# A change to a kernel

A Trainium2 kernel in Tile. Each change is traced through the code before it is run; then its result is given, and at the end why.

## The inputs

From the reference program:

~~~python
D_MODEL = 2048
BATCH = 1
SEQ = 256
DEPTH = 1
MEM_LEN = 256
MLA_HEADS = 8
Q_LORA = 512
KV_LORA = 512
QK_NOPE = 128
QK_ROPE = 64
V_HEAD = 128
ROPE_THETA = 10000.0
MLA_OUT = MLA_HEADS * V_HEAD
CONV_WIDTH = 1024
CONV_K = 3
X_HEADS = 4
X_HEAD_DIM = 256
X_WIDTH = X_HEADS * X_HEAD_DIM
D_FF = 5632
FFN_CONV_K = 3
N_BRANCH = 3
Q_BLOCK = 128
EPS = 1e-6
SPLITS = (Q_LORA, KV_LORA, QK_ROPE, CONV_WIDTH, CONV_WIDTH, CONV_WIDTH, X_WIDTH, N_BRANCH * D_MODEL)
IN_COLS = Q_LORA + KV_LORA + QK_ROPE + 3 * CONV_WIDTH + X_WIDTH + N_BRANCH * D_MODEL
kernel_name = "hybrid_mla_shortconv_memxattn_convffn_encoder"
_drawn_inputs = setup_inputs
def setup_inputs(seed: int = 0) -> dict:
    key = jax.random.key(seed)
    ks = jax.random.split(key, 24)
    L = DEPTH
    f32 = jnp.float32
    def nrm(k, shape, scale):
        return jax.random.normal(k, shape, f32) * scale
    def gain(k, shape):
        return 1.0 + 0.01 * jax.random.normal(k, shape, f32)
    return {
        "x": nrm(ks[0], (BATCH, SEQ, D_MODEL), 1.0),
        "mem": nrm(ks[1], (BATCH, MEM_LEN, D_MODEL), 1.0),
        "positions": jnp.broadcast_to(jnp.arange(SEQ, dtype=jnp.int32), (BATCH, SEQ)),
        "mix_norm": gain(ks[2], (L, D_MODEL)),
        "w_in": nrm(ks[3], (L, D_MODEL, IN_COLS), D_MODEL ** -0.5),
        "q_norm": gain(ks[4], (L, Q_LORA)),
        "w_uq": nrm(ks[5], (L, Q_LORA, MLA_HEADS * (QK_NOPE + QK_ROPE)), Q_LORA ** -0.5),
        "kv_norm": gain(ks[6], (L, KV_LORA)),
        "w_ukv": nrm(ks[7], (L, KV_LORA, MLA_HEADS * (QK_NOPE + V_HEAD)), KV_LORA ** -0.5),
        "w_o_mla": nrm(ks[8], (L, MLA_OUT, D_MODEL), MLA_OUT ** -0.5),
        "conv_w": nrm(ks[9], (L, CONV_K, CONV_WIDTH), CONV_K ** -0.5),
        "w_out_conv": nrm(ks[10], (L, CONV_WIDTH, D_MODEL), CONV_WIDTH ** -0.5),
        "mem_norm": gain(ks[11], (L, D_MODEL)),
        "w_mem_kv": nrm(ks[12], (L, D_MODEL, 2 * X_WIDTH), D_MODEL ** -0.5),
        "w_o_mem": nrm(ks[13], (L, X_WIDTH, D_MODEL), X_WIDTH ** -0.5),
        "gate_bias": nrm(ks[14], (L, N_BRANCH * D_MODEL), 0.01),
        "w_o": nrm(ks[15], (L, D_MODEL, D_MODEL), D_MODEL ** -0.5),
        "ffn_norm": gain(ks[16], (L, D_MODEL)),
        "w_up": nrm(ks[17], (L, D_MODEL, 2 * D_FF), D_MODEL ** -0.5),
        "ffn_conv_w": nrm(ks[18], (L, FFN_CONV_K, 2 * D_FF), FFN_CONV_K ** -0.5),
        "w_down": nrm(ks[19], (L, D_FF, D_MODEL), D_FF ** -0.5),
        "final_norm": gain(ks[20], (D_MODEL,)),
    }
def setup_inputs(seed=0):
    import zlib
    import numpy as np
    out = dict(_drawn_inputs(seed))
    spreads = {}
    factors = {'mix_norm': 5.858,
     'q_norm': 64.0,
     'kv_norm': 64.0,
     'mem_norm': 64.0,
     'gate_bias': 33.803,
     'ffn_norm': 64.0,
     'final_norm': 32.94}
    for name, (base, spread) in spreads.items():
        noise = np.random.default_rng([zlib.crc32(name.encode()), seed]).standard_normal(out[name].shape)
        drawn = base * np.exp(spread * noise) if base else spread * noise
        out[name] = __import__('jax').numpy.asarray(drawn.astype(out[name].dtype))
    for name, factor in factors.items():
        out[name] = (out[name] * factor).astype(out[name].dtype)
    return out
~~~

## The kernel

This version passes the check below. Parts that the changes do not touch are left out, as marked.

~~~python
import math
from contextlib import ExitStack
import numpy as np
import concourse.bass as bass
import concourse.tile as tile
from concourse import mybir
from concourse._compat import with_exitstack
from concourse.masks import make_identity
F32 = mybir.dt.float32
F32R = mybir.dt.float32r
I32 = mybir.dt.int32
AF = mybir.ActivationFunctionType
ALU = mybir.AluOpType
AX = mybir.AxisListType
PSUM = bass.MemoryType.PSUM
P = 128
D = 2048
T = 256
KC = D // P
QL = 512
HEADS = 8
NOPE = 128
ROPE = 64
VD = 128
CW = 1024
XH = 4
XD = 256
FF = 5632
NFF = FF // P
NG = 2
GF = NFF // NG
EPS = 1e-6
WB = 2048
# ... lines 34 to 41 stand in the diff
NCOLS = _n
def _parts(c, bits, n):
    out = []
    for _ in range(n - 1):
        m, e = math.frexp(c)
        part = math.ldexp(round(math.ldexp(m, bits)), e - bits)
        out.append(part)
        c -= part
    out.append(c)
# ... lines 51 to 64 stand in the diff
    nc = tc.nc
    ctx.enter_context(nc.allow_low_precision(reason="float32r halves hold float32 exactly"))
    const = ctx.enter_context(tc.tile_pool(name="const", bufs=1))
    raws = ctx.enter_context(tc.tile_pool(name="raws", bufs=3))
    his = ctx.enter_context(tc.tile_pool(name="his", bufs=3))
    los = ctx.enter_context(tc.tile_pool(name="los", bufs=2))
    slots = ctx.enter_context(tc.tile_pool(name="slots", bufs=54))
    tmp = ctx.enter_context(tc.tile_pool(name="tmp", bufs=2))
    tiny = ctx.enter_context(tc.tile_pool(name="tiny", bufs=2))
    mmps = ctx.enter_context(tc.tile_pool(name="mmps", bufs=5, space=PSUM))
    atps = ctx.enter_context(tc.tile_pool(name="atps", bufs=3, space=PSUM))
    def f32(ap):
        return ap.bitcast(F32)
    def slot(name, dtype=F32):
        return slots.tile([P, 2 * T], dtype, tag="slot", name=name)
# ... lines 80 to 87 stand in the diff
    def col(name, i=0):
        if name == "fcw":
            return taps[:, i : i + 1]
        c = COLS[name] + i
        return cols[:, c : c + 1]
    ident = const.tile([P, P], F32, name="ident")
    make_identity(nc, ident)
    ones = const.tile([P, P], F32, name="ones")
    nc.gpsimd.memset(ones, 1.0)
    mhalf = const.tile([P, 2], F32, name="mhalf")
    nc.gpsimd.memset(mhalf, -0.5)
    begun = const.tile([P, 2], F32, name="begun")
    nc.scalar.activation(begun, mhalf, AF.Square)
    def load(src, n=WB, pieces=1):
        raw = raws.tile([P, WB], F32, tag="raw", name="raw")
        w = n // pieces
        for i in range(pieces):
            s = slice(i * w, (i + 1) * w)
            nc.sync.dma_start(raw[:, s], src[:, s])
            yield raw
    def halves(raw, n=WB, pieces=1):
        hi = his.tile([P, WB], F32R, tag="hi", name="hi")
        lo = los.tile([P, WB], F32R, tag="lo", name="lo")
        w = n // pieces
        for i in range(pieces):
            s = slice(i * w, (i + 1) * w)
            nc.scalar.activation(hi[:, s], raw[:, s], AF.Copy)
            nc.vector.tensor_tensor(lo[:, s], raw[:, s], f32(hi[:, s]), op=ALU.subtract)
        return hi, lo
    def block(src, n=WB, pieces=1):
        for raw in load(src, n, pieces):
            pass
        return halves(raw, n, pieces)
    def psum(pool=mmps, tag="mm"):
        return pool.tile([P, 2 * T], F32, tag=tag, name="ps")
    def mm(hi, lo, off, xs):
        ps = psum()
        acc(ps, hi, lo, off, xs, True, True)
        return ps
    def acc(ps, hi, lo, off, xs, first, final):
        n = len(xs)
        ks = [slice(off + k * P, off + (k + 1) * P) for k in range(n)]
        whole = n - 1 if final else n
        for k in range(whole):
            nc.tensor.matmul(ps, hi[:, ks[k]], xs[k], start=first and k == 0, stop=False)
        for k in range(n):
            nc.tensor.matmul(ps[:, 0:T], lo[:, ks[k]], xs[k][:, 0:T], start=False, stop=False)
        for k in range(whole, n):
            nc.tensor.matmul(ps, hi[:, ks[k]], xs[k], start=False, stop=True)
    def acc1(ps, hi, lo, off, xs, first, final):
        p1 = ps[:, 0:T]
        n = len(xs)
        for k, x in enumerate(xs):
            s = slice(off + k * P, off + (k + 1) * P)
            start, stop = first and k == 0, final and k == n - 1
            nc.tensor.matmul(p1, hi[:, s], x[:, 0:T], start=start, stop=False)
            nc.tensor.matmul(p1, lo[:, s], x[:, 0:T], start=False, stop=False)
            nc.tensor.matmul(p1, hi[:, s], x[:, T:], start=False, stop=stop)
    def mm1(hi, lo, off, xs):
        ps = psum()
        acc1(ps, hi, lo, off, xs, True, True)
        return ps[:, 0:T]
    def total(ps):
        hl = temp("hl")
        nc.scalar.activation(hl, ps[:, T:], AF.Copy)
        t = temp("t")
        nc.vector.tensor_tensor(t, ps[:, 0:T], hl, op=ALU.add)
        return t
    def split(dst, src, gain=None):
        w = dst.shape[1] // 2
        if gain is None:
            nc.scalar.activation(dst[:, 0:w], src, AF.Copy)
            nc.vector.tensor_tensor(dst[:, w:], src, f32(dst[:, 0:w]), op=ALU.subtract)
        else:
            nc.scalar.activation(dst[:, 0:w], src, AF.Copy, scale=gain)
            nc.vector.scalar_tensor_tensor(
                dst[:, w:], src, gain, f32(dst[:, 0:w]), op0=ALU.mult, op1=ALU.subtract
            )
    def scaled(p1, by, name, gain=None):
        t = temp("t")
        nc.vector.tensor_tensor(t, p1, by, op=ALU.mult)
        d = slot(name, F32R)
        split(d, t, gain)
        return d
    def square_sum(sq, t, first):
        if first:
            nc.scalar.activation(sq, t, AF.Square)
        else:
            s = temp("s")
            nc.scalar.activation(s, t, AF.Square)
            nc.vector.tensor_tensor(sq, sq, s, op=ALU.add)
    def feature_sums(sq):
        ps = atps.tile([P, 2 * T], F32, tag="at", name="psm")
        for h in range(2):
            nc.tensor.matmul(
                ps[:, h : h + 1], sq[:, h * P : (h + 1) * P], ones[:, 0:1], start=True, stop=True
            )
        return ps[:, 0:2]
    def rsqrt(e, name):
        r = const.tile([P, 2], F32, name=name + "r")
        nc.gpsimd.tensor_tensor(r, e, mhalf, op=ALU.pow)
        return r
    def norm_factor(sq, n, name):
        e = tiny.tile([P, 2], F32, tag=name + "e", name=name + "e")
        nc.vector.tensor_scalar(e, feature_sums(sq), 1.0 / n, EPS, op0=ALU.mult, op1=ALU.add)
        return rsqrt(e, name)
    def spread(r, dst=None):
        ps = atps.tile([P, 2 * T], F32, tag="at", name="pss")
        for h in range(2):
            dg = tmp.tile([P, P], F32, tag="dg", name="dg")
            nc.vector.tensor_scalar(dg, ident, r[:, h : h + 1], None, op0=ALU.mult)
            nc.tensor.matmul(ps[:, h * P : (h + 1) * P], ones, dg, start=True, stop=True)
        if dst is None:
            return ps[:, 0:T]
        nc.scalar.activation(dst, ps[:, 0:T], AF.Copy)
        return dst
    class Tokens:
        def __init__(self, src, gain, name):
            self.src, self.gain, self.name = src, gain, name
            self.raw, self.xs, self.sq = [], [], temp("sq")
        def load(self, n):
            i = len(self.raw)
            t = self.raw[-1][0] if i % 2 else slots.tile([P, 2 * T], F32, tag="raw", name="xr", bufs=4)
            o = (i % 2) * T
            nc.sync.dma_start(t[:, o : o + n * T], self.src[:, i * T : (i + n) * T])
            self.raw += [(t, (i + j) % 2) for j in range(n)]
        def split(self, i):
            d = slot(f"{self.name}{i}", F32R)
            split(d, half(*self.raw[i]), col(self.gain, i))
            self.xs.append(d)
    def square(tok, k):
        square_sum(tok.sq, half(*tok.raw[k]), k == 0)
    win = iter(range(a["win"].shape[0]))
    def wblock(pieces=1):
        return block(a["win"][next(win)], pieces=pieces)
    wake = psum(atps, "at")
    for i in range(WAKE):
        nc.tensor.matmul(wake[:, 0:P], ones, ident, start=True, stop=True)
    tok = Tokens(a["xT"], "mix", "h")
    xs = tok.xs
    wl = [load(a["wkv"][b], pieces=4) for b in range(3)]
    for i in range(4):
        raw = next(wl[0])
        tok.load(1)
        wl[0] = wl[0] if i < 3 else raw
    for b in range(1, 3):
        for i in range(4):
            if i % 2 == 0:
                tok.load(2)
            raw = next(wl[b])
        wl[b] = raw
# ... lines 239 to 241 left out
    first = [psum(atps, "at") for _ in range(2)] + [psum() for _ in range(2)]
    for b in range(4):
        raw = wl[b] if b < 3 else next(load(a["wkv"][b]))
        hi, lo = halves(raw, pieces=4)
        for k in range(4 * b, 4 * b + 4):
            tok.split(k)
            for i in range(4):
                acc1(first[i], hi, lo, (4 * (k % 4) + i) * P, [xs[k]], k == 0, k == KC - 1)
            square(tok, k)
    def latent(p1, z, sq, gain, i):
        split(z, p1, col(gain, i))
        square_sum(sq, p1, i == 0)
    mem = Tokens(a["memT"], "mem", "m")
    ms = mem.xs
    zkv = [slot(f"zkv{i}", F32R) for i in range(4)]
    zq = [slot(f"zq{i}", F32R) for i in range(4)]
    kvsq, qsq = temp("sq"), temp("sq")
    for i in range(4):
        latent(first[i][:, 0:T], zkv[i], kvsq, "kvn", i)
    for i in range(4):
        latent(mm1(*wblock(2 if i == 0 else 1), 0, xs), zq[i], qsq, "qn", i)
        if i == 0:
            rs = norm_factor(tok.sq, D, "x")
            rsb = spread(rs, const.tile([P, T], F32, name="rsb"))
            rs2 = const.tile([P, 2], F32, name="rs2")
            nc.vector.tensor_tensor(rs2, rs, rs, op=ALU.mult)
            rs2b = const.tile([P, T], F32, name="rs2b")
            nc.vector.tensor_tensor(rs2b, rsb, rsb, op=ALU.mult)
        for _ in range(2):
            mem.load(2)
        for k in range(4 * i, 4 * i + 4):
            mem.split(k)
            square(mem, k)
    def latent_factor(sq, name, scale):
# ... lines 276 to 279 left out
        nc.vector.tensor_scalar(e, e, EPS, None, op0=ALU.add)
        f = const.tile([P, 2], F32, name=name + "f")
        nc.vector.scalar_tensor_tensor(f, rsqrt(e, name), scale, rs, op0=ALU.mult, op1=ALU.mult)
# ... lines 283 to 294 left out
    def values(src, n, nblk, xs, name):
        ps = [psum() for _ in range(2)]
        for b in range(nblk):
            hi, lo = block(src[n * nblk + b])
            for k in range(4):
# ... lines 300 to 302 left out
                for h in range(2):
                    xh = x[:, h * P : (h + 1) * P]
                    xl = x[:, T + h * P : T + (h + 1) * P]
# ... lines 306 to 308 left out
        vs = []
# ... lines 310 to 316 left out
    fb = const.tile([P, 2 * T], F32, name="fb")
# ... lines 318 to 325 left out
    nc.vector.tensor_scalar(ang, ang, col("invf"), None, op0=ALU.mult)
    for unit, parts in ((TWO_PI * STEP, COARSE), (TWO_PI, FINE)):
# ... lines 328 to 338 left out
    nc.vector.tensor_scalar(neg, neg, -1.0, math.pi / 2, op0=ALU.mult, op1=ALU.add)
    nc.scalar.activation(sin, ang, AF.Sin)
    nc.scalar.activation(cos, neg, AF.Sin)
    nc.vector.tensor_scalar(sin, sin, col("sign"), None, op0=ALU.mult)
    def rope(x, w):
        sw = slot("sw")
# ... lines 345 to 349 left out
        for i in range(w):
            nc.vector.tensor_tensor(half(x, i), half(x, i), cos, op=ALU.mult)
            nc.vector.tensor_tensor(half(sw, i), half(sw, i), sin, op=ALU.mult)
            nc.vector.tensor_tensor(half(x, i), half(x, i), half(sw, i), op=ALU.add)
    def products(q, k):
        return [(q[:, 0:T], k[:, 0:T]), (q[:, T:], k[:, 0:T]), (q[:, 0:T], k[:, T:])]
    def attend(terms, row, vslices, name, res):
        ps = atps.tile([P, 2 * T], F32, tag="at", name="pss")
        for h in range(2):
            for i, (q, k) in enumerate(terms):
                nc.tensor.matmul(
                    half(ps, h), q[:, h * P : (h + 1) * P], k, start=i == 0, stop=i == len(terms) - 1
                )
        nm = tiny.tile([P, 2], F32, tag="nm", name="nm")
        nc.vector.tensor_reduce(
            nm, ps.rearrange("p (h k) -> p h k", h=2), axis=AX.X, op=ALU.max, negate=True
        )
        sm = tiny.tile([P, 2], F32, tag="sm", name="sm")
        p = slot("p")
        for h in range(2):
            nc.scalar.activation(
                half(p, h), half(ps, h), AF.Exp, bias=nm[:, h : h + 1], accum_out=sm[:, h : h + 1]
            )
        rc = tiny.tile([P, 2], F32, tag="rc", name="rc")
        nc.vector.reciprocal(rc, sm)
        for h in range(2):
            nc.vector.scalar_tensor_tensor(
                half(p, h), half(p, h), rc[:, h : h + 1], row, op0=ALU.mult, op1=ALU.mult
            )
        yield
        pst = atps.tile([P, 2 * T], F32, tag="at", name="pst")
        for c in range(2):
            for h in range(2):
                o = c * T + h * P
                nc.tensor.transpose(
                    pst[:, o : o + P], p[:, h * T + c * P : h * T + (c + 1) * P], ident
                )
        ph, pl = slot("ph", F32R), slot("pl", F32R)
        nc.scalar.activation(ph, pst, AF.Copy)
        nc.vector.tensor_tensor(pl, pst, f32(ph), op=ALU.subtract)
        yield
        for j, v in enumerate(vslices):
            po = atps.tile([P, 2 * T], F32, tag="at", name="po")
            for c, (vh, vl) in enumerate(v):
                nc.tensor.matmul(po[:, 0:T], vh, half(ph, c), start=c == 0, stop=False)
                nc.tensor.matmul(po[:, 0:T], vl, half(ph, c), start=False, stop=False)
                nc.tensor.matmul(po[:, 0:T], vh, half(pl, c), start=False, stop=c == 1)
            o = slot(f"{name}{j}", F32R)
            split(o, po[:, 0:T])
            res.append(o)
    oa, om = [], []
    kn, qn, qr, vn = {}, {}, {}, {}
    def latent_head(h):
        e = half(qr[h // 2], h % 2)
        c = slice((h % 4) * P, (h % 4 + 1) * P)
        return attend(
            products(qn[h], kn[h]) + [(e, krs[:, 0:T]), (e, krs[:, T:])], half(fb, 0),
            [[(vh[:, c], vl[:, c]) for vh, vl in vn[h // 4]]], f"oa{h}_", oa,
        )
    def memory_head(h):
        vsl = []
        for j in range(2):
            c = slice((h % 2) * T + j * P, (h % 2) * T + (j + 1) * P)
            vsl.append([(vh[:, c], vl[:, c]) for vh, vl in vx[h // 2]])
        return attend(
            products(qx[2 * h], kx[2 * h]) + products(qx[2 * h + 1], kx[2 * h + 1]), half(mb, 0),
            vsl, f"om{h}_", om,
        )
    flying = []
    def advance(start=None):
        for g in list(flying):
            if next(g, 0) == 0:
                flying.remove(g)
        if start is not None:
            next(start)
            flying.append(start)
    raw = next(load(a["wkr"], KC * ROPE))
    wk = his.tile([P, WB], F32R, tag="hi", name="wk")
    wk4 = wk.rearrange("p (k h c) -> p k h c", k=KC, h=2)
    raw3 = raw[:, 0 : KC * ROPE].rearrange("p (k c) -> p k c", k=KC)
    nc.scalar.activation(wk4[:, :, 0, :], raw3, AF.Copy)
    nc.vector.tensor_tensor(wk4[:, :, 1, :], raw3, f32(wk4[:, :, 0, :]), op=ALU.subtract)
    ps = psum()
    for k, x in enumerate(xs):
        nc.tensor.matmul(ps, wk[:, k * P : (k + 1) * P], x, start=k == 0, stop=k == KC - 1)
    both = total(ps)
    qx = []
    for i in range(8):
        qx.append(scaled(total(mm(*wblock(), 0, xs)), rsb, f"qx{i}", XD**-0.5))
        if i == 0:
            fold = tmp.tile([P, P], F32, tag="dg", name="fold")
            for h in range(2):
                nc.vector.tensor_tensor(
                    fold[:, 64 * h : 64 * h + 64], ident[:, 0:64], ident[:, 64:], op=ALU.add
                )
            ps = atps.tile([P, 2 * T], F32, tag="at", name="psk")
            nc.tensor.matmul(ps[:, 0:T], fold, both, start=True, stop=True)
            kr = slot("kr")
            nc.vector.tensor_tensor(half(kr, 0), ps[:, 0:T], rsb, op=ALU.mult)
            rope(kr, 1)
            krs = slot("krs", F32R)
            split(krs, half(kr, 0))
        advance(memory_head(i // 2) if i % 2 == 1 else None)
    def conv(x, dst, w, wi, wn):
        nc.scalar.activation(dst, x, AF.Copy, scale=col(w, wn + wi))
        nc.vector.scalar_tensor_tensor(
            dst[:, 1:T], x[:, 0 : T - 1], col(w, wi), dst[:, 1:T], op0=ALU.mult, op1=ALU.add
        )
        nc.vector.scalar_tensor_tensor(
            dst[:, 0 : T - 1], x[:, 1:T], col(w, 2 * wn + wi), dst[:, 0 : T - 1],
            op0=ALU.mult, op1=ALU.add,
        )
    yc = []
    def gated_conv():
        for i in range(8):
            v = temp("cv")
            ps = mm(*wblock(), 0, xs)
            nc.scalar.activation(v, ps[:, T:], AF.Copy)
            nc.vector.tensor_tensor(v, ps[:, 0:T], v, op=ALU.add)
            yield
            nc.vector.tensor_tensor(v, total(mm(*wblock(), 0, xs)), v, op=ALU.mult)
            nc.vector.tensor_tensor(v, v, rs2b, op=ALU.mult)
            u = temp("u")
            conv(v, u, "cw", i, 8)
            yield
            t = temp("t")
            nc.vector.tensor_tensor(t, total(mm(*wblock(), 0, xs)), rsb, op=ALU.mult)
            nc.vector.tensor_tensor(u, u, t, op=ALU.mult)
            y = slot(f"yc{i}", F32R)
            split(y, u)
            yc.append(y)
            yield
    def keys(b):
        hi, lo = block(a["wuk"][b])
        for i in range(4):
            kn[4 * b + i] = scaled(mm1(hi, lo, i * 4 * P, zkv), half(fb, 0), f"kn{4 * b + i}")
    def queries(b):
        hi, lo = block(a["wuq"][b])
        for i in range(4):
            qn[4 * b + i] = scaled(mm1(hi, lo, i * 4 * P, zq), half(fb, 1), f"qn{4 * b + i}")
    def rotary_queries():
        hi, lo = block(a["wuq"][2])
        for i in range(2):
            q = slot("qr")
            for j in range(2):
                p1 = mm1(hi, lo, (2 * i + j) * 4 * P, zq)
                nc.vector.tensor_tensor(half(q, j), p1, half(fb, 1), op=ALU.mult)
            rope(q, 2)
            lows = slot("ql", F32R)
            for j in range(2):
                d = slot(f"qr{2 * i + j}", F32R)
                for e in range(2):
                    r, o = (slice(64 * n, 64 * n + 64) for n in (e, 1 - e))
                    x, low = half(q, j)[r], half(lows, j)[r]
                    nc.scalar.activation(half(d, e)[r], x, AF.Copy)
                    nc.vector.tensor_tensor(low, x, f32(half(d, e)[r]), op=ALU.subtract)
                    nc.gpsimd.dma_start(half(d, e)[o], low)
                qr[2 * i + j] = d
    gc = gated_conv()
    next(gc)
    advance()
    def latent_values(n):
        vn[n] = values(a["wuv"], n, 1, zkv, "vn")
    jobs = {"r": rotary_queries}
    for b in range(2):
        jobs.update({
            f"k{b}": lambda b=b: keys(b),
            f"v{b}": lambda b=b: latent_values(b),
            f"q{b}": lambda b=b: queries(b),
        })
    for step in STEPS.split():
        next(gc, None)
        if step in jobs:
            jobs[step]()
        advance(latent_head(int(step)) if step.isdigit() else None)
    for _ in gc:
        advance()
# ... lines 527 to 688 stand in the diff
def _blocks(w, per):
    t = _rows(w)
    n, p, kc, c = t.shape
    return t.reshape(n // per, per, p, kc, c).transpose(0, 2, 1, 3, 4).reshape(n // per, p, -1)
def _wide(w, per):
# ... lines 694 to 699 stand in the diff
            w_out_conv, mem_norm, w_mem_kv, w_o_mem, gate_bias, w_o, ffn_norm, w_up, ffn_conv_w,
            w_down, final_norm):
    def feature_major(t):
        return t[0].T.reshape(KC, P, T).transpose(1, 0, 2).reshape(P, KC * T)
    o_kr = 2 * QL
    o_c = o_kr + ROPE
    o_qx = o_c + 3 * CW
    o_g = o_qx + XH * XD
    r = np.arange
# ... lines 709 to 716 stand in the diff
    keys = (h * (NOPE + VD) + r(NOPE)).ravel()
    vals = (h * (NOPE + VD) + NOPE + r(VD)).ravel()
    inv_freq = (10000.0 ** (-r(0, ROPE, 2) / ROPE)).astype(np.float32)
# ... lines 720 to 733 stand in the diff
        "memT": feature_major(mem),
        "pos": np.broadcast_to(positions[0], (P, T)),
        "cols": np.concatenate(cols, axis=1),
        "taps": _colmajor(ffn_conv_w[0]),
        "wkv": _wide(w_in[0][:, QL : 2 * QL], 4),
        "wkr": w_in[0][:, o_kr:o_c].reshape(KC, P, ROPE).transpose(1, 0, 2).reshape(P, KC * ROPE),
        "win": _blocks(w_in[0][:, np.concatenate(order)], 1),
        "wmk": _blocks(w_mem_kv[0][:, : XH * XD], 1),
        "wmv": _wide(w_mem_kv[0][:, XH * XD :], 4),
# ... lines 743 to 756 stand in the diff
    from concourse.bass_utils import run_bass_kernel_spmd as _run
    laid = _layout(**{k: np.asarray(v) for k, v in inputs.items()})
    nc = _bacc.Bacc("TRN2", target_bir_lowering=False, num_devices=1)
    arrays, aps = {}, {}
    for name, v in laid.items():
        v = np.ascontiguousarray(v)
        arrays[f"in_{name}"] = v
        aps[name] = nc.dram_tensor(
            f"in_{name}", v.shape, mybir.dt.from_np(v.dtype), kind="ExternalInput"
        ).ap()
    out = nc.dram_tensor("out_0", OUT_SHAPE, F32, kind="ExternalOutput").ap()
# ... lines 768 to 775 stand in the diff
~~~

## The check

Each version is built for the chip and then run in the instruction-level simulator with its race detector on. The run must end, and the outputs must be finite and agree with the reference within bounds. A version can fail by a data race, a semaphore race, a deadlock, NaN or inf, wrong values, a read of memory that it has not written, or a refusal by the build. The simulator fills memory that was never written with NaN and refuses most reads of bytes that still belong to an earlier tile. Tile gives a tile its slot at its first write; tiles of one tag take their slots in the order in which the code first writes them, while other ready work may be reordered; a deadlock over slots is found when the kernel is built.

## Change 1, to the kernel above

~~~diff
--- before.py
+++ after.py
@@ -34,8 +34,8 @@
 COLS = {}
 _n = 0
 for _name, _w in (
-    ("mix", KC), ("mem", KC), ("qn", 4), ("kvn", 4), ("ffn", KC), ("fin", KC),
-    ("gb", 3 * KC), ("cw", 3 * 8), ("invf", 1), ("sign", 1),
+    ("mix", KC), ("mem", KC), ("qn", 4), ("kvn", 4), ("ffn", KC),
+    ("cw", 3 * 8), ("invf", 1), ("sign", 1),
 ):
     COLS[_name] = _n
     _n += _w
@@ -51,14 +51,14 @@
     return [float(np.float32(x)) for x in out]
 TWO_PI = 2.0 * math.pi
 WAKE = 6
-TAIL = 4
-LEAD = 5
+NW = D // 512
+KEPT = 10
 STEPS = "r - k0 v0 - q0 0 1 2 3 k1 v1 q1 4 5 - 6 - 7 -"
 STEP = 4096.0
 COARSE = _parts(TWO_PI * STEP, 7, 5)
 FINE = _parts(TWO_PI, 11, 4)
 MAGIC = 12582912.0
-OUT_SHAPE = (2, P, KC * P)
+OUT_SHAPE = (2, P, D)
 PI_IN = 3.1415925
 @with_exitstack
 def tile_kernel(ctx: ExitStack, tc: tile.TileContext, a, out):
@@ -80,8 +80,11 @@
     def half(t, i):
         return t[:, i * T : (i + 1) * T]
     def temp(name):
-        tag, bufs = {"hl": ("hl", 2), "t": ("t", 3), "s": ("s", 2), "sq": ("sq", 3)}.get(name, ("w", 8))
-        return tmp.tile([P, T], F32, tag=tag, name=name, bufs=bufs)
+        tag, bufs = {"hl": ("hl", 2), "t": ("t", 3), "s": ("s", 2), "sq": ("sq", 3)}.get(name, ("w", 4))
+        w = 2 * T if tag == "w" else T
+        return tmp.tile([P, w], F32, tag=tag, name=name, bufs=bufs)[:, 0:T]
+    def wide(name):
+        return tmp.tile([P, 2 * T], F32, tag="w", name=name, bufs=4)
     cols = const.tile([P, NCOLS], F32, name="cols")
     nc.scalar.dma_start(cols, a["cols"])
     taps = const.tile([P, 6 * NFF], F32, name="taps")
@@ -527,162 +530,178 @@
     while flying:
         advance()
     assert len(oa) == HEADS and len(om) == 2 * XH and len(yc) == 8
+    def project(src, n, xs, hook=None):
+        ps = [psum() for _ in range(2)]
+        per = WB // 512
+        for b in range(0, len(xs), per):
+            cnt = min(per, len(xs) - b)
+            hi, lo = block(src[n][:, b * 512 : (b + cnt) * 512], n=cnt * 512)
+            for k in range(cnt):
+                if hook is not None and b + k == len(xs) - 4:
+                    hook()
+                for h in range(2):
+                    multiply(ps[h], xs[b + k], h, hi, lo, k, b + k == 0, b + k == len(xs) - 1)
+        return ps
+    def multiply(ps, x, h, hi, lo, k, first, final):
+        xh, xl = x[:, h * P : (h + 1) * P], x[:, T + h * P : T + (h + 1) * P]
+        s = slice(k * 512, (k + 1) * 512)
+        nc.tensor.matmul(ps, xh, hi[:, s], start=first, stop=False)
+        nc.tensor.matmul(ps, xh, lo[:, s], start=False, stop=False)
+        nc.tensor.matmul(ps, xl, hi[:, s], start=False, stop=final)
+    def turned(src, dst, gain=None):
+        for c in range(0, 4, 2):
+            pt = psum(atps, "at")
+            for j in range(2):
+                for h in range(2):
+                    o = j * T + h * P
+                    nc.tensor.transpose(
+                        pt[:, o : o + P], src[h][:, (c + j) * P : (c + j + 1) * P], ident
+                    )
+            for j in range(2):
+                split(dst[c + j], half(pt, j), None if gain is None else col("ffn", gain + c + j))
     mg = [slot(f"mg{i}", F32R) for i in range(KC)]
-    for pair in range(KC // 2):
-        ms_ = [None, None]
+    pending = []
+    def flush():
+        while pending:
+            pending.pop(0)()
+    for n in range(NW):
+        ms_ = [slot(f"m{h}") for h in range(2)]
         for br, (w, src) in enumerate((("woa", oa), ("woc", yc), ("wom", om))):
+            bias = wide("bias")
+            nc.scalar.dma_start(bias, a["gb"][:, br * D + n * 512 : br * D + (n + 1) * 512])
+            gp = project(a["wg"], br * NW + n, xs, flush)
             gs = []
-            for j in range(2):
-                hi, lo = wblock()
-                t = total(mm(hi, lo, 0, xs))
-                nc.vector.tensor_tensor(t, t, rsb, op=ALU.mult)
-                g = temp(f"g{j}")
-                nc.scalar.activation(g, t, AF.Sigmoid, bias=col("gb", br * KC + 2 * pair + j))
+            for h in range(2):
+                g = ms_[h] if br == 0 else wide("g")
+                nc.vector.scalar_tensor_tensor(
+                    g, gp[h], rs[:, h : h + 1], bias, op0=ALU.mult, op1=ALU.add
+                )
+                nc.scalar.activation(g, g, AF.Sigmoid)
                 gs.append(g)
-            hi, lo = block(a[w][pair])
-            for j in range(2):
-                t = total(mm(hi, lo, j * 8 * P, src))
-                if br == 0:
-                    ms_[j] = temp(f"mg{j}")
-                    nc.vector.tensor_tensor(ms_[j], t, gs[j], op=ALU.mult)
-                else:
-                    nc.vector.tensor_tensor(t, t, gs[j], op=ALU.mult)
-                    nc.vector.tensor_tensor(ms_[j], ms_[j], t, op=ALU.add)
-        for j in range(2):
-            split(mg[2 * pair + j], ms_[j])
-    x2 = [slot(f"xr{i}") for i in range(KC // 2)]
-    h2 = []
-    fsq = temp("sq")
-    for i in range(KC):
-        if i % 2 == 0:
-            nc.sync.dma_start(x2[i // 2], a["xT"][:, i * T : (i + 2) * T])
-        hi, lo = block(a["wo"][i])
-        t = total(mm(hi, lo, 0, mg))
-        x = half(x2[i // 2], i % 2)
-        nc.vector.tensor_tensor(x, x, t, op=ALU.add)
-        d = slot(f"h2_{i}", F32R)
-        split(d, x, col("ffn", i))
-        h2.append(d)
-        square_sum(fsq, x, i == 0)
+            bp = project(a[w], n, src)
+            for h in range(2):
+                nc.vector.tensor_tensor(gs[h], bp[h], gs[h], op=ALU.mult)
+                if br:
+                    nc.vector.tensor_tensor(ms_[h], ms_[h], gs[h], op=ALU.add)
+        pending.append(lambda ms_=ms_, n=n: turned(ms_, mg[4 * n : 4 * n + 4]))
+    x2 = [[slot(f"x2{h}") for n in range(NW)] for h in range(2)]
+    h2 = [slot(f"h2_{i}", F32R) for i in range(KC)]
+    fst = const.tile([P, 2 * NW], F32, name="fst")
+    def squares(st, x, h, n):
+        junk = wide("junk")
+        nc.scalar.activation(junk, x, AF.Square, accum_out=st[:, h * NW + n : h * NW + n + 1])
+    def mean_square(st, name, cnt=NW):
+        e = tiny.tile([P, 2], F32, tag=name + "e", name=name + "e")
+        nc.vector.tensor_reduce(
+            e, st.rearrange("p (h n) -> p h n", h=2)[:, :, 0:cnt], axis=AX.X, op=ALU.add
+        )
+        nc.vector.tensor_scalar(e, e, 1.0 / D, EPS, op0=ALU.mult, op1=ALU.add)
+        return e
+    for n in range(NW):
+        for h in range(2):
+            nc.sync.dma_start(x2[h][n], a["xr"][h][:, n * 512 : (n + 1) * 512])
+        ps = project(a["wo"], n, mg, flush)
+        for h in range(2):
+            x = x2[h][n]
+            nc.vector.tensor_tensor(x, ps[h], x, op=ALU.add)
+            squares(fst, x, h, n)
+        pending.append(
+            lambda n=n: turned([x2[h][n] for h in range(2)], h2[4 * n : 4 * n + 4], 4 * n)
+        )
     rfb = []
     def up(c):
-        ps = [mm(*block(a["wup"][2 * c + part]), 0, h2) for part in range(2)]
+        ps = []
+        for part in range(2):
+            hi, lo = block(a["wup"][2 * c + part])
+            ps.append(psum())
+            if pending:
+                for k in range(KC - 4):
+                    s_ = slice(k * P, (k + 1) * P)
+                    nc.tensor.matmul(ps[-1], hi[:, s_], h2[k], start=k == 0, stop=False)
+                flush()
+                for k in range(KC):
+                    s_ = slice(k * P, (k + 1) * P)
+                    nc.tensor.matmul(ps[-1][:, 0:T], lo[:, s_], h2[k][:, 0:T], start=False, stop=False)
+                for k in range(KC - 4, KC):
+                    s_ = slice(k * P, (k + 1) * P)
+                    nc.tensor.matmul(ps[-1], hi[:, s_], h2[k], start=False, stop=k == KC - 1)
+            else:
+                acc(ps[-1], hi, lo, 0, h2, True, True)
         if not rfb:
-            rfb.append(spread(norm_factor(fsq, D, "f"), half(fb, 0)))
-        ab = []
+            rfb.append(spread(rsqrt(mean_square(fst, "f"), "f"), half(fb, 0)))
+        us, vs = wide("u"), wide("v")
         for part in range(2):
             t = total(ps[part])
-            u = temp(f"u{part}")
+            u, v = half(us, part), half(vs, part)
             nc.vector.tensor_tensor(u, t, rfb[0], op=ALU.mult)
-            v = temp(f"v{part}")
             conv(u, v, "fcw", part * NFF + c, 2 * NFF)
-            ab.append(v)
-        s = temp("si")
-        nc.scalar.activation(s, ab[0], AF.Silu)
-        nc.vector.tensor_tensor(s, s, ab[1], op=ALU.mult)
+        s = half(us, 0)
+        nc.scalar.activation(s, half(vs, 0), AF.Silu)
+        nc.vector.tensor_tensor(s, s, half(vs, 1), op=ALU.mult)
         f = slot(f"f{c}", F32R)
         split(f, s)
         return f
-    osq = temp("sq")
-    wdn = iter(range(a["wdn"].shape[0]))
-    def down(fs, tiles, last):
-        n = len(fs) // 2
-        for i in range(tiles):
-            ps = psum()
-            for b in range(2):
-                hi, lo = block(a["wdn"][next(wdn)], n=n * P)
-                acc(ps, hi, lo, 0, fs[b * n : (b + 1) * n], b == 0, b == 1)
-            x = half(x2[i // 2], i % 2)
-            nc.vector.tensor_tensor(x, x, total(ps), op=ALU.add)
-            if last:
-                square_sum(osq, x, i == 0)
-                nc.scalar.activation(x, x, AF.Copy, scale=col("fin", i))
-    ready = []
+    ost = const.tile([P, 2 * NW], F32, name="ost")
+    gains = [slot("gains") for n in range(NW)]
     for g in range(NG):
-        fs = ready + [up(c) for c in range(g * GF + len(ready), (g + 1) * GF)]
-        ready = [up((g + 1) * GF)] if g < NG - 1 else []
+        fs = [up(c) for c in range(g * GF, (g + 1) * GF)]
         last = g == NG - 1
-        down(fs, KC - TAIL if last else KC, last)
-    gains = slot("gains")
-    nc.scalar.dma_start(gains, a["fing"])
-    rows = []
+        if last:
+            for n in range(NW):
+                nc.scalar.dma_start(gains[n], a["fing"][:, n * 512 : (n + 1) * 512])
+        for n in range(NW - last):
+            ps = project(a["wdn"], g * NW + n, fs)
+            for h in range(2):
+                x = x2[h][n]
+                nc.vector.tensor_tensor(x, ps[h], x, op=ALU.add)
+                if last:
+                    squares(ost, x, h, n)
+                    nc.vector.tensor_tensor(x, x, gains[n], op=ALU.mult)
+    n = NW - 1
+    rest = mean_square(ost, "o", NW - 1)
+    po = [psum() for _ in range(2)]
+    def finish(h):
+        y = x2[h][n]
+        nc.vector.tensor_tensor(y, po[h], y, op=ALU.add)
+        squares(ost, y, h, n)
+        m = tiny.tile([P, 1], F32, tag="om", name="om")
+        nc.vector.tensor_scalar(
+            m, ost[:, h * NW + n : h * NW + n + 1], 1.0 / D, rest[:, h : h + 1],
+            op0=ALU.mult, op1=ALU.add,
+        )
+        r = tiny.tile([P, 1], F32, tag="or", name="or")
+        nc.gpsimd.tensor_tensor(r, m, mhalf[:, 0:1], op=ALU.pow)
+        nc.vector.tensor_tensor(y, y, gains[n], op=ALU.mult)
+        res = raws.tile([P, WB], F32, tag="raw", name="res")
+        for i in (0, n, 1, 2):
+            s = slice(i * 512, (i + 1) * 512)
+            if i in (0, 1):
+                nc.scalar.activation(res[:, s], x2[h][i], AF.Copy, scale=r)
+            else:
+                nc.vector.tensor_scalar(res[:, s], x2[h][i], r, None, op0=ALU.mult)
+            (nc.sync if i in (n, 2) else nc.scalar).dma_start(out[h][:, s], res[:, s])
+    late = []
+    src = a["wdn"][(NG - 1) * NW + n]
+    for b in range(0, GF, 4):
+        cnt = min(4, GF - b)
+        raw = raws.tile([P, WB], F32, tag="raw", name="raw")
+        nc.sync.dma_start(raw[:, 0 : cnt * 512], src[:, b * 512 : (b + cnt) * 512])
+        if b + cnt <= GF - KEPT:
+            hi, lo = halves(raw)
+            for k in range(cnt):
+                for h in range(2):
+                    multiply(po[h], fs[b + k], h, hi, lo, k, b + k == 0, False)
+            continue
+        for k in range(cnt):
+            hi, lo = slot("wh", F32R), slot("wl", F32R)
+            piece = raw[:, k * 512 : (k + 1) * 512]
+            nc.scalar.activation(hi, piece, AF.Copy)
+            nc.vector.tensor_tensor(lo, piece, f32(hi), op=ALU.subtract)
+            late.append((b + k, hi, lo))
     for h in range(2):
-        pt = atps.tile([P, 2 * T], F32, tag="at", name="ptr")
-        for c in range(TAIL):
-            src = half(x2[(KC - TAIL + c) // 2], c % 2)
-            nc.tensor.transpose(pt[:, c * P : (c + 1) * P], src[:, h * P : (h + 1) * P], ident)
-        rows.append(slot(f"rows{h}"))
-        nc.scalar.activation(rows[h], pt, AF.Copy)
-    rest = tiny.tile([P, 2], F32, tag="rest", name="rest")
-    nc.vector.tensor_scalar(rest, feature_sums(osq), 1.0 / D, EPS, op0=ALU.mult, op1=ALU.add)
-    po = [psum() for _ in range(2)]
-    def part(h, c, hi, lo):
-        f = fs[c]
-        fh, fl = f[:, h * P : (h + 1) * P], f[:, T + h * P : T + (h + 1) * P]
-        nc.tensor.matmul(po[h], fh, hi, start=c == 0, stop=False)
-        nc.tensor.matmul(po[h], fh, lo, start=False, stop=False)
-        nc.tensor.matmul(po[h], fl, hi, start=False, stop=c == GF - 1)
-    left = (KC - TAIL) * P
-    def finish(h):
-        y, junk = slot(f"y{h}"), slot("junk")
-        nc.vector.tensor_tensor(y, po[h], rows[h], op=ALU.add)
-        m = tiny.tile([P, 2], F32, tag="om", name="om")
-        nc.scalar.activation(junk, y, AF.Square, accum_out=m[:, 0:1])
-        nc.vector.tensor_scalar(
-            m[:, 1:2], m[:, 0:1], 1.0 / D, rest[:, h : h + 1], op0=ALU.mult, op1=ALU.add
-        )
-        r = tiny.tile([P, 1], F32, tag="or", name="or")
-        nc.gpsimd.tensor_tensor(r, m[:, 1:2], mhalf[:, 0:1], op=ALU.pow)
-        dg = tmp.tile([P, P], F32, tag="dg", name="dg")
-        nc.vector.tensor_scalar(dg, ident, r, None, op0=ALU.mult)
-        ps = atps.tile([P, 2 * T], F32, tag="at", name="pso")
-        spread_in = nc.tensor.matmul(ps[:, 0:P], ones, dg, start=True, stop=True)
-        res = raws.tile([P, WB], F32, tag="raw", name="res")
-        g = slot(f"g{h}")
-        nc.vector.tensor_tensor(g, y, gains, op=ALU.mult)
-        nc.scalar.activation(res[:, left:], g, AF.Copy, scale=r)
-        by = ps[:, 0:P].unsqueeze(1).to_broadcast([P, 2, P])
-        for i in range((KC - TAIL) // 2):
-            x = x2[i].rearrange("p (j t) -> p j t", j=2)[:, :, h * P : (h + 1) * P]
-            o = res[:, 2 * i * P : 2 * (i + 1) * P].rearrange("p (j t) -> p j t", j=2)
-            nc.vector.tensor_tensor(o, x, by, op=ALU.mult)
-            if i % 2:
-                s = slice(2 * (i - 1) * P, 2 * (i + 1) * P)
-                nc.sync.dma_start(out[h][:, s], res[:, s])
-            elif i == 0:
-                nc.sync.dma_start(out[h][:, left:], res[:, left:])
-        return spread_in.ins
-    kept = []
-    for b in range(0, GF, 4):
-        raw = raws.tile([P, WB], F32, tag="raw", name="raw")
-        n = min(4, GF - b)
-        for j in range(n // 2):
-            nc.sync.dma_start(raw[:, j * 1024 : (j + 1) * 1024], a["wdt"][b // 2 + j])
-        if b + 8 <= GF:
-            hi, lo = halves(raw)
-            hls = [tuple(t[:, k * 512 : (k + 1) * 512] for t in (hi, lo)) for k in range(4)]
-        else:
-            hls = [(slot("wh", F32R), slot("wl", F32R)) for _ in range(n)]
-            for k, (hi, lo) in enumerate(hls):
-                src = raw[:, k * 512 : (k + 1) * 512]
-                nc.scalar.activation(hi, src, AF.Copy)
-                nc.vector.tensor_tensor(lo, src, f32(hi), op=ALU.subtract)
-        todo = [(b + k, *hl) for k, hl in enumerate(hls)]
-        if b + 12 > GF:
-            kept += todo
-            continue
-        for args in todo:
-            for h in range(2):
-                part(h, *args)
-    for args in kept:
-        part(0, *args)
-    between = finish(0)
-    for args in kept[:LEAD]:
-        part(1, *args)
-    with tc.issue_after(between):
-        for args in kept[LEAD:]:
-            part(1, *args)
-    finish(1)
+        for k, hi, lo in late:
+            multiply(po[h], fs[k], h, hi, lo, 0, False, k == GF - 1)
+        finish(h)
 def _rows(w):
     k, n = w.shape
     return w.reshape(k // P, P, n // P, P).transpose(2, 1, 0, 3)
@@ -694,6 +713,10 @@
     k, n = w.shape
     t = w.reshape(k // (P * per), per, P, n // 512, 512).transpose(3, 0, 2, 1, 4)
     return t.reshape(-1, P, per * 512)
+def _groups(w, parts=1):
+    k, n = w.shape
+    t = w.reshape(parts, k // (P * parts), P, n // 512, 512).transpose(0, 3, 2, 1, 4)
+    return t.reshape(parts * (n // 512), P, -1)
 def _colmajor(v):
     return np.asarray(v).reshape(-1, P).T
 def _layout(x, mem, positions, mix_norm, w_in, q_norm, w_uq, kv_norm, w_ukv, w_o_mla, conv_w,
@@ -709,8 +732,6 @@
     order = [r(QL), r(o_qx, o_g)]
     for i in range(8):
         order += [o_c + part * CW + i * P + r(P) for part in (0, 2, 1)]
-    for pair in range(KC // 2):
-        order += [o_g + br * D + 2 * pair * P + r(2 * P) for br in range(3)]
     h = r(HEADS)[:, None]
     nope = (h * (NOPE + ROPE) + r(NOPE)).ravel()
     rot = (h * (NOPE + ROPE) + NOPE + r(ROPE)).ravel()
@@ -720,14 +741,9 @@
     sign = np.where(r(P) % 64 < 32, -1.0, 1.0).astype(np.float32)
     cols = [
         _colmajor(mix_norm[0]), _colmajor(mem_norm[0]), _colmajor(q_norm[0]),
-        _colmajor(kv_norm[0]), _colmajor(ffn_norm[0]), _colmajor(final_norm),
-        _colmajor(gate_bias[0]), _colmajor(conv_w[0]),
+        _colmajor(kv_norm[0]), _colmajor(ffn_norm[0]), _colmajor(conv_w[0]),
         inv_freq[r(P) % 32][:, None], sign[:, None],
     ]
-    per = GF // 2
-    dn = w_down[0].reshape(2 * NG, per, P, KC, P).transpose(0, 3, 2, 1, 4)
-    dn = dn.reshape(NG, 2, KC, P, per * P).transpose(0, 2, 1, 3, 4)
-    dn = dn.reshape(2 * NG * KC, P, per * P)[: 2 * (NG * KC - TAIL)]
     up = _blocks(w_up[0], 1).reshape(2, NFF, P, WB).transpose(1, 0, 2, 3).reshape(2 * NFF, P, WB)
     return {
         "xT": feature_major(x),
@@ -743,14 +759,16 @@
         "wuk": _blocks(w_ukv[0][:, keys], 4),
         "wuv": _wide(w_ukv[0][:, vals], 4),
         "wuq": _blocks(w_uq[0][:, np.concatenate([nope, rot])], 4),
-        "woa": _blocks(w_o_mla[0], 2),
-        "woc": _blocks(w_out_conv[0], 2),
-        "wom": _blocks(w_o_mem[0], 2),
-        "wo": _blocks(w_o[0], 1),
+        "wg": _groups(w_in[0][:, o_g:]),
+        "gb": np.broadcast_to(gate_bias[0], (P, 3 * D)),
+        "woa": _groups(w_o_mla[0]),
+        "woc": _groups(w_out_conv[0]),
+        "wom": _groups(w_o_mem[0]),
+        "wo": _groups(w_o[0]),
+        "xr": x[0].reshape(2, P, D),
         "wup": up,
-        "wdn": dn,
-        "wdt": _wide(w_down[0][(NG - 1) * GF * P :, D - TAIL * P :], 2),
-        "fing": np.broadcast_to(final_norm[D - TAIL * P :], (P, TAIL * P)),
+        "wdn": _groups(w_down[0], NG),
+        "fing": np.broadcast_to(final_norm, (P, D)),
     }
 def kernel(**inputs):
     import concourse.bacc as _bacc
@@ -768,8 +786,4 @@
     with tile.TileContext(nc, schedule_with_timeline_sim=True) as tc:
         tile_kernel(tc, aps, out)
     res = _run(nc, [arrays], core_ids=[0]).results[0]["out_0"]
-    n = KC - TAIL
-    res = np.asarray(res)
-    left = res[:, :, : n * P].reshape(2, P, n, P).transpose(0, 3, 2, 1).reshape(T, n * P)
-    right = res[:, :, n * P :].reshape(T, TAIL * P)
-    return np.concatenate([left, right], axis=1)[None]
+    return np.asarray(res).reshape(1, T, D)
~~~

### Trace

1. Hunks in order.
- `COLS` drops `fin` and `gb`.
- `TAIL` and `LEAD` give way to `NW = 4` and `KEPT = 10`. `OUT_SHAPE` stays (2, 128, 2048).
- `temp`: tag `w` goes from 8 tiles of [128, 256] to 4 of [128, 512]. The new `wide` shares tag `w`.
- New `project`, `multiply` and `turned` work token-major, with tags `mm`, `at`, `raw`, `hi`, `lo`.
- Merge loop: `ms_` in `slot`; `bias` and `g` in `w`; deferred `pending`.
- `x2` is 8 slots loaded from `xr`; `h2` is 16 slots; `fst`, `junk`.
- `up`: split accumulation around `flush()`; `us` and `vs` in `w`.
- Down projection, `gains` (4 slots), `ost`, `finish`, `late`.
- Host: `_groups`, `wg`, `gb`, `xr`, `wdn`, `fing`, and a plain final reshape.

2. Constants and host layout. `COLS` lists mix, mem, qn, kvn, ffn, cw, invf, sign, and the host list has the same order. `order` loses the gate blocks and the gate `wblock()` calls go too. `_groups` yields index part·(n/512) + j, with the free axis chunk·512 + column. For `wg`, column group `br * NW + n` starts at br·2048 + n·512, which is also the `gb` slice. `wdn[g * NW + n]` holds 22 chunks, matching `fs`. No mismatch.

3. Does tag `w` with 4 slots suffice? SBUF use is 4 × 2 KiB against 8 × 1 KiB before, so equal. `gated_conv` holds `v` and `u`, and the printed jobs use `slot` and `t`. Lines 318 to 338 and the body of `values` are left out, so any `w` use there is not judged. Merge loop: `bias` plus two `g` make 3. The old `g` tiles are released by the `ms_ += gs` adds, which need only earlier work. In `up`, `us` and `vs` make 2, and a `junk` has no reader.

4. `project` groups. `ps[0]` and `ps[1]` are separate [128, 512] fp32 tiles, one 2 KiB bank each. For 16 chunks b = 0, 4, 8, 12: `start` at b + k = 0 and `stop` at 15. For 22 chunks the last block has b = 20, cnt = 2, n = 1024, and `halves` writes `hi[:, 0:1024]`, all that k = 0, 1 read. The operands `xh` and `hi` are both F32R, with output width 512. At most `gp` and `bp` are live, 4 of 5 `mm` slots. The next `gp` takes the fifth slot and one freed by the sigmoid inputs.

5. Does the deferred `turned` run before `mg` is read? The hook fires at `b + k == len(xs) - 4`, which is 12. For n = 0 to 2 it fires in the next n's first gate projection, which reads only `xs`. For n = 3 it fires in `project(a["wo"], 0, mg, flush)` at chunk 12, before `multiply` reads `mg[12]`. The transposes write an `at` tile, a different bank from the open `mm` groups. `turned` puts feature chunk c + j, token half h, at `j * T + h * P`, so `half(pt, j)` is [feature, 256 tokens]. The lambda binds `ms_` and `n` as defaults.

6. `slot` count against 54. Merge at n = 3: `xs` 16, `oa`/`yc`/`om` 24, `ms_` 2. `mg[0:8]` are written by then, giving 50. `ms_` of n = 2 are still live at the flush. The new `ms_` is first written after `gp`, which is after the flush. At the flush: 40 + 2 + 8 + 4 = 54. After it the old `ms_` are released: 52 + 2 = 54. The count is exactly at the limit, provided nothing else in `slot` is live. `sin` and `cos` have their last read in `rope`, earlier. `mg[12:16]` come after `xs` and the branch inputs die. The `wo` phase holds 16 + 8 + 16 = 40. Group 0: `h2` 16 + `x2` 8 + `fs` 22 = 46. Group 1's `fs` replace those. `gains` arrive at up to 46 + 4 = 50. The tail holds `x2` 8, `gains` 4, `fs` 22 and `late` 2 × 10 = 20, which is 54, and `fs[0:12]` may be freed earlier. It fits with no spare slot in the merge loop.

7. Gates. `rs` is [128 tokens, 2] from `feature_sums`, so `rs[:, h]` matches the token-major `gp[h]`. The op has one PSUM tensor input, and `bias` is broadcast over partitions. The `bias` DMA sits on the scalar queue and waits for a `w` slot, which is freed by vector adds that need no later scalar work. The in-place `Sigmoid` and the multiply with `bp[h]` are ordered by Tile. At br = 0, `gs` is `ms_`, so no add is needed.

8. `x2` and `h2`. `xr[h]` is tokens h·128 onward. `turned(..., 4 * n)` applies `col("ffn", 4n + c + j)` per feature partition. With n = 0, `gain` is 0, and the test is `gain is None`, so the gain still applies. The last pending item runs in the first `up`: chunks 0 to 11 of `hi`, `flush()`, then all `lo`, then 12 to 15 with `stop`. All transposes read `x2` before the down adds overwrite it, in code order. `fst` has all 8 columns written before `mean_square`.

9. Is each `accum_out` column fresh? Each `squares` call targets its own column, once for `fst` and once for `ost`. The Trainium skill ("ScalarE activation tables") states that the results are summed along the free dimension, here 512 features of one token. The sum over n then gives 2048 features, divided by `D`.

10. `up` aliasing. `s = half(us, 0)` is written by `Silu` after `conv` has read `u`. `vs` halves are fully written by `conv`'s first `Copy`. The function is unchanged in value.

11. Does `rest` read unwritten `ost`? `mean_square(ost, "o", NW - 1)` reads `[:, :, 0:3]`, columns 0 to 2 and 4 to 6. The loop `range(NW - last)` writes those for n = 0 to 2. Columns 3 and 7 are written in `finish` by `squares` before `m` reads them. `m` = column/D + `rest`, where `rest` already carries `EPS`.

12. Tail. `GF - KEPT` = 12. b = 0, 4, 8 give b + cnt = 4, 8, 12 and run directly with full `raw`. b = 12, 16, 20 go to `late`, chunks 12 to 21, and read only the loaded `cnt * 512` columns. `multiply(..., 0, False, k == GF - 1)` slices 0:512 of a slot. `po[h]` starts at chunk 0 and stops at 21. Squares are taken before the `gains` multiply, for all four n. `res` slices 0, 3, 1, 2 cover 2048 columns, each written before its DMA. `res` takes a `raw` slot freed by the splits. `out[h]` is token-major, matching `reshape(1, T, D)`.

13. Weighing. No unwritten read, index slip or clashing PSUM group was found. The remaining risk is a slot deadlock at build: 54 of 54 `slot` tiles at n = 3, and `w` cut to 4 with some users left out. The riskiest new access is the read of `mg[12:16]` and `h2[12:16]`, closed by `if hook is not None and b + k == len(xs) - 4: hook()` and by `flush()` in `up`. The forecast is a pass.

Verdict before the run: it passes the check (chance of passing: 72 in 100).

### Result

The version passed the check. It also gave the right result on a Trainium2 chip.

## Why change 1 passed

A near version deadlocked:

~~~text
DeadlockException: Deadlock detected!
Tile xr_754 (needed by I-755, InstDMACopy from kernel.py::215) is waiting for a slot of tag 'raw' of pool 'slots' (bufs=4); all of that tag's slots are held by xr_580, xr_582, xr_666, xr_668.
Tile sq_470 (needed by I-587, InstActivation from kernel.py::177) is waiting for a slot of tag 'sq' (without tag= or offset=, a tile's tag is its name) of pool 'tmp' (bufs=2); all of that tag's slots are held by sq_479, sq_480.
Tile s_603 (needed by I-604, InstActivation from kernel.py::180) is waiting for a slot of tag 's' (without tag= or offset=, a tile's tag is its name) of pool 'tmp' (bufs=2); all of that tag's slots are held by s_591, s_597.
[cut]
~~~

From that version to this one:

~~~diff
--- before.py
+++ after.py
@@ -81,5 +81,5 @@
         return t[:, i * T : (i + 1) * T]
     def temp(name):
-        tag, bufs = {"hl": ("hl", 2), "t": ("t", 3), "s": ("s", 2), "sq": ("sq", 2)}.get(name, ("w", 4))
+        tag, bufs = {"hl": ("hl", 2), "t": ("t", 3), "s": ("s", 2), "sq": ("sq", 3)}.get(name, ("w", 4))
         w = 2 * T if tag == "w" else T
         return tmp.tile([P, w], F32, tag=tag, name=name, bufs=bufs)[:, 0:T]
~~~

The rewritten `tag, bufs = ...` line keeps `"sq": ("sq", 3)`, although the change removes `fsq` and `osq`. Three is still needed early: `kvsq`, `qsq` and `mem.sq` are live together inside the `zq` loop.

The near version has `("sq", 2)`. By creation order, `sq_470` is likely `mem.sq` and `sq_479`, `sq_480` are `kvsq`, `qsq`, since eight `zkv`/`zq` tiles lie between. `square(mem, 0)` (I-587) waits for a slot.

The rule is the check's: a tile gets its slot at its first write, and tiles of one tag are first written in code order. The next mem squares likely fill `s_591` and `s_597`, whose add into `sq` needs `mem.sq`, so `s_603` waits. `qsq`'s next `square_sum` needs a later `s`, so `qsq` is never finished or released. The release of `kvsq` depends on left-out lines; the message shows it still held. The `xr` tiles likely wait for their squares, which stalls `xr_754`.

With three slots, `norm_factor(tok.sq, D, "x")` frees one for `mem.sq` and the cycle does not form.

In the new code, the tightest count is `slot` at n = 3: 16 + 24 + 12 + 2 = 54 of 54. The early reads of `mg[12:16]` are closed by `b + k == len(xs) - 4: hook()`.

The trace in hindsight. The forecast was right. Steps 5, 6 and 8 decided it: flush placement and the 54-slot count.

Step 6 says "16 + 8 + 16 = 40" for the `wo` phase. `h2[12:16]` is first written in `up`, after the last `mg` read, so the peak is at most 16 + 8 + 12 = 36.

No step counted tag `sq`, on the rewritten line, where the near version deadlocked.

Steps 3 and 6 rested on left-out lines (`values`, `sin`, `cos`). Step 9 assumed the accumulator starts fresh per instruction, which the cited page does not state. The pass and the chip run settle these doubts and the slot risk in step 13.

To carry over. When a change rewrites a tag-to-`bufs` table or removes some users of a tag, recount the peak live tiles of every tag in that table over the remaining users in first-write order. Include any second tag whose tiles are released only through the first.
